# Modulated dual attention with routed experts, then two multi-branch mixing layers

A Trainium2 kernel in Tile, and a series of changes to it. Each change is traced through the code, then its result is given.

The sync queue streams weights into `raw` tiles, ScalarE and VectorE split them into high and low `F32R` parts, and TensorE accumulates three products per block in PSUM. The front part computes `mod` from six `ada` groups, two attention branches, the `w_o` projection and the router; the experts and two calls of `layer` follow. Much of the code is written as generators, and `take` and `weave` decide where each step of a generator stands in the code. Tile derives all semaphores from reads and writes and gives each tile a slot of its pool at the first write, in code order within a tag. Inside the router region `manual_schedule` keeps TensorE, VectorE and ScalarE in code order.

## The inputs

The reference program's inputs, by name, type and shape:

~~~text
x: float32 [1, 256, 1024]
c: float32 [1, 1024]
positions: int32 [1, 256]
rel_bias: float32 [32, 4]
w_ada: float32 [1, 1024, 6144]
b_ada: float32 [1, 6144]
norm1_g: float32 [1, 1024]
w_in: float32 [1, 1024, 2208]
mla_cq_g: float32 [1, 384]
w_uq: float32 [1, 384, 768]
mla_ckv_g: float32 [1, 256]
w_ukv: float32 [1, 256, 1024]
mla_q_g: float32 [1, 96]
mla_k_g: float32 [1, 96]
diff_q_g: float32 [1, 64]
diff_k_g: float32 [1, 64]
lambda_q1: float32 [1, 64]
lambda_k1: float32 [1, 64]
lambda_q2: float32 [1, 64]
lambda_k2: float32 [1, 64]
diff_subln_g: float32 [1, 128]
w_o: float32 [1, 1024, 1024]
norm2_g: float32 [1, 1024]
w_rg: float32 [1, 1024, 4]
b_rg: float32 [1, 4]
w_re: float32 [1, 1024, 16]
b_re: float32 [1, 16]
w_gate: float32 [1, 16, 1024, 512]
w_up: float32 [1, 16, 1024, 512]
w_down: float32 [1, 16, 512, 1024]
meta_2: float32 [16, 1024]
w_in_2: float32 [2, 1024, 17424]
conv_a_2: float32 [2, 3, 1024]
ssd_conv_w_2: float32 [2, 4, 2048]
ssd_conv_b_2: float32 [2, 2048]
ssd_dt_bias_2: float32 [2, 16]
ssd_a_log_2: float32 [2, 16]
ssd_d_2: float32 [2, 16]
ssd_norm_2: float32 [2, 1024]
w_branch_2: float32 [2, 4, 1024, 1024]
w_out_2: float32 [2, 1024, 1024]
w_ffn_in_2: float32 [2, 1024, 5632]
w_ffn_out_2: float32 [2, 2816, 1024]
norm_mix_pre_2: float32 [2, 1024]
norm_mix_post_2: float32 [2, 1024]
norm_ffn_pre_2: float32 [2, 1024]
norm_ffn_post_2: float32 [2, 1024]
~~~

## The kernel

This version passes the check below. Parts that the changes do not touch are left out, as marked.

~~~python
import math
from contextlib import ExitStack
import numpy as np
import concourse.bass as bass
import concourse.bacc as bacc
import concourse.tile as tile
from concourse import mybir
from concourse._compat import with_exitstack
from concourse.bass_utils import run_bass_kernel_spmd as _run
F32 = mybir.dt.float32
F32R = mybir.dt.float32r
BF16 = mybir.dt.bfloat16
I32 = mybir.dt.int32
AF = mybir.ActivationFunctionType
ALU = mybir.AluOpType
AX = mybir.AxisListType
P = 128
D = 1024
KD = D // P
SEQ = 256
META = 16
T2 = SEQ + META
EPS = 1e-6
NEG = -1e30
NEXP = 16
DFF = 2816
KFF = DFF // P
def _chunks(w, per):
    k, f = w.shape
    kt, mt = k // P, f // P
    a = w.reshape(kt, P, mt // per, per, P).transpose(2, 1, 3, 0, 4)
    return np.ascontiguousarray(a).reshape(mt // per, P, per * kt * P)
def _rowsets(w, per):
    k, f = w.shape
    a = w.reshape(k // P // per, per, P, f).transpose(0, 2, 1, 3)
    return np.ascontiguousarray(a).reshape(k // P // per, P, per * f)
def _cols(v):
    return np.ascontiguousarray(v.reshape(-1, P).T)
ROPE4 = np.concatenate([np.arange(16), 16 + np.arange(16), 16 + np.arange(16), np.arange(16)])
QROWS = np.concatenate([np.arange(64), 64 + ROPE4])
QROWS2 = np.concatenate([64 + ROPE4, np.arange(64)])
KPE = np.concatenate([np.arange(32), np.arange(32), ROPE4[32:], ROPE4[32:]])
C1 = {}
C2 = {}
CC = {}
def _pack_cols(parts, index):
    at = 0
    out = []
    for name, a in parts:
        assert a.shape[0] == P and a.ndim == 2, name
        index[name] = (at, a.shape[1])
        at += a.shape[1]
        out.append(a)
    return np.ascontiguousarray(np.concatenate(out, axis=1))
def _rows(a, n=P):
    r = np.zeros((n, a.shape[1]), a.dtype)
    r[: a.shape[0]] = a
    return r
def _consts():
# ... lines 60 to 92 left out
    thrc = np.tile(np.array(thr, f32), 4)[:, None]
# ... lines 94 to 105 left out
    for h in range(4):
        lg = np.log(1.0 - 2.0 ** (-5.0 - h))
        c = np.arange(T2)
        full = np.where(c[None, :] >= p[:, None], np.exp(lg * np.maximum(c[None, :] - p[:, None], 0)), 0.0) / 16.0
        dec.append(full.astype(f32))
    m16 = _rows(np.where(np.arange(16)[None, :] < np.arange(16)[:, None], NEG, 0.0).astype(f32))
# ... lines 112 to 114 left out
def pack(i):
# ... lines 116 to 130 left out
    parts = c1 + [
# ... lines 132 to 135 left out
        ("kg", np.tile(kg[:64], 2)[:, None]), ("kpg", kg[64:][KPE][:, None]),
        ("dqg", np.tile(f["diff_q_g"][0], 2)[:, None]), ("dkg", np.tile(f["diff_k_g"][0], 2)[:, None]),
# ... lines 138 to 167 left out
    def mix(*ws):
        return np.stack([a.reshape(D, -1, P) for a in ws], axis=2).reshape(D, -1)
# ... lines 170 to 187 left out
        def heads(*ws):
            return np.concatenate([a.reshape(D, 4, -1) for a in ws], axis=2).reshape(D, -1)
# ... lines 190 to 202 left out
def kernel_body(ctx, tc, a, out, dbg=None):
    nc = tc.nc
    ET = mybir.EngineType
    PS = bass.MemoryType.PSUM
    const = ctx.enter_context(tc.tile_pool(name="const", bufs=1))
    wp = ctx.enter_context(tc.tile_pool(name="wp", bufs=3))
    sp = ctx.enter_context(tc.tile_pool(name="sp", bufs=3))
    hp = ctx.enter_context(tc.tile_pool(name="hp", bufs=1))
    mp = ctx.enter_context(tc.tile_pool(name="mp", bufs=1))
    act = nc.scalar.activation
    V = nc.vector
    def mm(o, l, r, start, stop):
        nc.tensor.matmul(o, l, r, start=start, stop=stop, skip_group_check=True)
    def stt(o, in0, s, in1, op0, op1):
        V.scalar_tensor_tensor(o, in0, s, in1, op0, op1)
    def show(name, ap):
        if dbg is not None and name in dbg:
            nc.sync.dma_start(dbg[name], ap)
    def hold(tag):
        return hp.tile([P, KD, T2], F32, name=tag, tag=tag)
    def raw_in(src, w=2048):
        raw = wp.tile([P, 2048], F32, name="raw", tag="raw")
        nc.sync.dma_start(raw[:, :w], src)
        return raw
    def split(s, n_el, pool=None):
        wh = (pool or sp).tile([P, 1024], F32R, name="wh", tag="wh")
        wl = (pool or sp).tile([P, 1024], F32R, name="wl", tag="wl")
        act(wh[:, :n_el], s, AF.Copy)
        V.tensor_sub(wl[:, :n_el], s, wh[:, :n_el].bitcast(F32))
        return wh, wl
    def wstream(src, kt, per, n):
        unit = max(1, 8 // kt)
        def units():
            for ci in range(n):
                raw = raw_in(src[ci], per * kt * P)
                for u in range(0, per, unit):
                    nu = min(unit, per - u)
                    n_el = nu * kt * P
                    yield nu, split(raw[:, u * kt * P:u * kt * P + n_el], n_el)
        def wk(w_, m):
            return lambda k: w_[:, (m * kt + k) * P:(m * kt + k + 1) * P]
        for nu, (wh, wl) in units():
            for m in range(nu):
                yield wk(wh, m), wk(wl, m)
    def acc_fm(ps, wh, wl, kt, xh, xl, k0=0, start=True, stop=True, cols=None):
        c = cols or slice(0, P)
        for k in range(kt):
            mm(ps, wh(k)[:, c], xh[k0 + k], start and k == 0, False)
            mm(ps, wh(k)[:, c], xl[k0 + k], False, False)
        for k in range(kt):
            mm(ps, wl(k)[:, c], xh[k0 + k], False, stop and k == kt - 1)
    def tok_rows(pss, src, per, xh, xl):
        kt = len(xh)
        for c in range(kt // per):
            raw = raw_in(src[c], per * 512)
            for u in range(per // 2):
                wh, wl = split(raw[:, u * 1024:(u + 1) * 1024], 1024)
                for i in range(2):
                    k, f = c * per + u * 2 + i, slice(i * 512, i * 512 + 512)
                    for j, ps in enumerate(pss):
                        t = slice(j * P, (j + 1) * P)
                        mm(ps, xh[k][:, t], wh[:, f], k == 0, False)
                        mm(ps, xh[k][:, t], wl[:, f], False, False)
                        mm(ps, xl[k][:, t], wh[:, f], False, k == kt - 1)
                yield
    nc.scalar.preload_act_table_set("natural_log_exp_and_others")
    ident = const.tile([P, P], F32, name="ident")
    nc.sync.dma_start(ident, a["ident"])
    ones = const.tile([P, P], F32, name="ones")
    nc.gpsimd.memset(ones, 1.0)
    nones = const.tile([P, P], F32, name="nones")
    nc.gpsimd.memset(nones, -1.0)
    eps = const.tile([P, 1], F32, name="eps")
    nc.gpsimd.memset(eps, EPS)
    identb = const.tile([P, P], BF16, name="identb")
    V.tensor_copy(identb, ident)
    def mk_hilo(pool, tag):
        def f(src, w):
            hi = pool.tile([P, T2], F32R, name=tag, tag=tag)[:, :w]
            lo = pool.tile([P, T2], F32R, name=tag, tag=tag)[:, :w]
            act(hi, src, AF.Copy)
            V.tensor_sub(lo, src, hi.bitcast(F32))
            return hi, lo
        return f
    def mk_rstd(scr):
        def f(ps, w, n, parts=P):
            r = scr(w, parts)
            act(r, ps, AF.Ln, scale=1.0 / n, bias=eps[:parts])
            act(r, r, AF.Exp, scale=-0.5)
            return r
        return f
    def sigm(scr, ps, w, eng=None):
        e = scr(w)
        act(e, ps, AF.Exp, scale=-1.0)
        (eng or V).tensor_scalar(e, e, 1e18, 1.0, ALU.min, ALU.add)
        act(e, e, AF.Ln)
        act(e, e, AF.Exp, scale=-1.0)
        return e
    mod = mp.tile([P, 48], F32, name="mod")
    cs = mp.tile([P, 8], F32, name="cs")
    cls = []
    for l in range(2):
        cl = mp.tile([P, a["cl"].shape[2]], F32, name=f"cl{l}")
        cls.append(cl)
    gate = mp.tile([P, 2, 16], F32, name="gate")
    sel = mp.tile([P, 2, 16], F32, name="sel")
    cnt = mp.tile([1, 1], I32, name="cnt")
    x1 = []
    moe = ExitStack()
    hm = moe.enter_context(tc.tile_pool(name="hm", bufs=1))
    def hbig(n):
        return hm.tile([P, 1024], F32R, name=f"hb{n}", tag=f"hb{n}")
    front = ExitStack()
    fp = front.enter_context(tc.tile_pool(name="fp", bufs=1))
    fs = front.enter_context(tc.tile_pool(name="fs", bufs=8))
    fw = front.enter_context(tc.tile_pool(name="fw", bufs=2))
    f2 = front.enter_context(tc.tile_pool(name="f2", bufs=4))
    ff = front.enter_context(tc.tile_pool(name="ff", bufs=6))
    fb = front.enter_context(tc.tile_pool(name="fb", bufs=4))
    fa = front.enter_context(tc.tile_pool(name="fa", bufs=2))
    pg = front.enter_context(tc.tile_pool(name="pg", bufs=2, space=PS))
    py = front.enter_context(tc.tile_pool(name="py", bufs=4, space=PS))
    pn = front.enter_context(tc.tile_pool(name="pn", bufs=1, space=PS))
    pb = front.enter_context(tc.tile_pool(name="pb", bufs=1, space=PS))
    def scr(w, parts=P):
        return fs.tile([P, 384], F32, name="s", tag="s")[:parts, :w]
    def fsc(w, parts=P):
        return ff.tile([P, SEQ], F32, name="f", tag="f")[:parts, :w]
    def keep(tag, w=SEQ, dt=F32):
        return fp.tile([P, w], dt, name=tag, tag=tag)
    def psg(w=512):
        return pg.tile([P, 512], F32, name="g", tag="g")[:, :w]
    def psy(w=512):
        return py.tile([P, 512], F32, name="y", tag="y")[:, :w]
    def psn(w=512):
        return pn.tile([P, 512], F32, name="n", tag="n")[:, :w]
    def psb(w=512):
        return pb.tile([P, 512], F32, name="b", tag="b")[:, :w]
    def khilo(tag, src, w=SEQ, big=None):
        t = keep(big or tag, 2 * w, F32R)
        hi, lo = t[:, :w], t[:, w:]
        act(hi, src, AF.Copy)
        V.tensor_sub(lo, src, hi.bitcast(F32))
        return hi, lo
    def sumsq(srcs, w, sc_, lhs=None):
        ps = psn(w)
        for n, s in enumerate(srcs):
            q = sc_(w)
            act(q, s, AF.Square)
            mm(ps, lhs if lhs is not None else ones, q, n == 0, n == len(srcs) - 1)
        return ps
    rstd_f = mk_rstd(fsc)
    rstd_s = mk_rstd(scr)
    ct, cv = mp.tile([P, 8], F32, name="ct"), mp.tile([P, 8], F32, name="cv")
# ... lines 357 to 361 left out
    half2 = fp.tile([P, 2, P], F32, name="half2")
# ... lines 363 to 365 left out
    onez = fp.tile([P, 15], F32, name="onez")
    nc.gpsimd.memset(onez, 0.0)
    nc.gpsimd.memset(onez[:, 7:8], 1.0)
    csz = fp.tile([P, KD, 15], F32, name="csz")
    nc.gpsimd.memset(csz, 0.0)
    V.tensor_copy(csz[:, :, 7], cs)
    def ada(group, eng):
        ps = psb(P)
        held = []
        for n, (ci, e) in enumerate(eng):
            if e is not None and group < 2:
                raw = raw_in(a["w_ada"][group * 4 + ci])
            else:
                raw = fw.tile([P, 2048], F32, name="araw", tag="araw")
                nc.sync.dma_start(raw, a["w_ada"][group * 4 + ci])
            rv = raw.rearrange("p (m k c) -> p m k c", m=2, k=KD)
            if e is not None:
                accu = fa.tile([P, 2, P], F32, name="accu", tag="accu")
                if e is V:
                    V.tensor_scalar(accu, rv[:, :, 0], cs[:, 0:1], None, ALU.mult)
                    for k in range(1, KD):
                        stt(accu, rv[:, :, k], cs[:, k:k + 1], accu, ALU.mult, ALU.add)
                else:
                    for m in range(2):
                        e.tensor_tensor(rv[:, m], rv[:, m], cs.unsqueeze(2).to_broadcast([P, KD, P]), ALU.mult)
                    e.tensor_tensor(rv[:, :, 0:4], rv[:, :, 0:4], rv[:, :, 4:8], ALU.add)
                    e.tensor_tensor(rv[:, :, 0:2], rv[:, :, 0:2], rv[:, :, 2:4], ALU.add)
                    e.tensor_tensor(accu, rv[:, :, 0], rv[:, :, 1], ALU.add)
                held.append((ci, accu))
            else:
                for m in range(2):
                    c = ci * 2 + m
                    for k in range(KD):
                        first = not any(q is None for _, q in eng[:n])
                        mm(ps[:8], csz[:, k, 7 - c:15 - c], rv[:, m, k], first and m == 0 and k == 0, False)
            if n < 3:
                yield
        for n, (ci, accu) in enumerate(held):
            for m in range(2):
                c = ci * 2 + m
                mm(ps[:8], onez[:, 7 - c:15 - c], accu[:, m], False, n == len(held) - 1 and m == 1)
        rows = fp.tile([8, P], F32, name="rows", tag="rows")
        V.tensor_copy(rows, ps[:8])
        cp = psb(8)
        nc.tensor.transpose(cp, rows, ident[:8, :8])
        s = slice(group * 8, group * 8 + 8)
        V.tensor_tensor(mod[:, s], cp, k1("b_ada")[:, s], ALU.add)
        yield
    def chain(*gs):
        for g in gs:
            yield from g
    def take(g, n):
        for _ in range(n):
            next(g, None)
    def mcol(group):
        return mod[:, group * 8:group * 8 + 8]
    c1 = fp.tile([P, a["c1"].shape[1]], F32, name="c1")
    def k1(n):
        s, w = C1[n]
        return c1[:, s:s + w]
    G_ = nc.gpsimd
    late = ((0, G_), (1, None), (2, V), (3, None))
    adas = chain(ada(0, ((0, None), (1, V), (2, None), (3, V))), ada(1, ((0, None), (1, V), (2, None), (3, V))), *[ada(n, late) for n in range(2, 5)], ada(5, tuple((n, None) for n in range(4))))
    posi = fp.tile([P, 320], I32, name="posi")
    nc.scalar.dma_start(posi, a["pos"])
    nc.scalar.dma_start(c1, a["c1"])
    posf = fp.tile([P, 320], F32, name="posf")
    V.tensor_copy(posf, posi)
    take(adas, 3)
    xall = hold("h")
    nc.sync.dma_start(xall[:, :, META:], a["xT"])
    x = [xall[:, k, META:] for k in range(KD)]
    take(adas, 5)
    iota = const.tile([P, SEQ], F32, name="iota")
    nc.scalar.dma_start(iota, a["iota"])
    for l in range(2):
        nc.scalar.dma_start(cls[l], a["cl"][l])
    m_att = fp.tile([P, 384], BF16, name="m_att")
    nc.gpsimd.tensor_copy(m_att, k1("m_att"))
    sh1, sc1, g1, sh2, sc2, g2 = [mcol(n) for n in range(6)]
    colA = mp.tile([P, 16], F32, name="colA")
# ... lines 447 to 479 left out
    for r0, cc in ((64, slice(0, SEQ)), (0, slice(SEQ, 2 * SEQ))):
        act(csq[r0:r0 + 32, cc], csk[0:32], AF.Copy)
        act(csq[r0 + 32:r0 + 64, cc], csk[64:96], AF.Copy)
    dps = psb(4)
    mm(dps, k1("step")[:32], k1("relb")[:32], True, True)
    delta = mp.tile([P, 4], F32, name="delta")
    V.tensor_copy(delta, dps)
    dblk = mp.tile([P, 4, 4], F32, name="dblk")
    V.tensor_tensor(dblk, k1("kblk").unsqueeze(2).broadcast_to([P, 4, 4]), delta.unsqueeze(1).broadcast_to([P, 4, 4]), ALU.mult)
    dpart, dres = [], dblk.rearrange("p k h -> p (k h)")
    for n in range(3):
        d = mp.tile([P, 16], BF16, name=f"dp{n}")
        V.tensor_copy(d, dres)
        if n < 2:
            r = mp.tile([P, 16], F32, name=f"dr{n}")
# ... lines 495 to 497 left out
    thr = fp.tile([P, 64], F32, name="thr")
    V.tensor_scalar(thr, posf[:, SEQ:], k1("thr"), None, ALU.subtract)
    bias = fp.tile([P, 384, 4], F32, name="bias")
    def bias_gen():
        for qt, n in ((0, 0), (1, 0), (1, 1)):
            bps = psb().rearrange("p (k h) -> p k h", h=4)
            for g in range(32):
                gk = n * 32 + g
                sm = fb.tile([P, P], BF16, name="sm", tag="sm", bufs=8)
# ... lines 507 to 519 left out
    def diff_proj():
        pss = [psy(), psy()]
        yield from tok_rows(pss, a["w_dv"], 4, hh, hl)
        for j in range(2):
            act(dvt[j], pss[j], AF.Copy)
        for m in range(4):
            for lst, col, nm in ((dqs, "dqg", "dq"), (dks, "dkg", "dk")):
                ps = psg(SEQ)
                acc_fm(ps, *next(st), KD, hh, hl)
                r = rstd_f(sumsq([ps], SEQ, fsc, k1("blk64")), SEQ, 64)
                t = keep(f"{nm}{m}")
# ... lines 531 to 535 left out
    for m in range(5):
        ps = psg(SEQ)
        acc_fm(ps, *next(st), KD, hh, hl)
        t = keep(f"cqkv{m}")
        act(t, ps, AF.Copy)
        take(biases, 2)
        (cqs if m < 3 else ckvs).append(t)
    def normed(tag, ts, n, cols):
# ... lines 544 to 552 left out
    ckh, ckl = normed("ckv", ckvs, 256, k1("ckv"))
    ps = psg(SEQ)
    acc_fm(ps, *next(st), KD, hh, hl)
    sqt = fsc(SEQ)
    act(sqt[:32], ps[:32], AF.Square)
# ... lines 558 to 562 left out
    stt(kp, ps, k1("kpg"), csk, ALU.mult, ALU.mult)
    take(dproj, 1)
    take(biases, 2)
    yps = psn(SEQ)
    mm(yps, k1("ysum"), kp, True, True)
# ... lines 568 to 570 left out
    def fs2():
        return f2.tile([P, 2, SEQ], F32, name="f2", tag="f2")
    st2 = wstream(a["w_uk"], 2, 4, 1)
    ks = []
    for m in range(4):
        ps = psg(SEQ)
        acc_fm(ps, *next(st2), 2, ckh, ckl)
        q = fsc(SEQ)
        act(q, ps, AF.Square)
        take(dproj, 1)
        sps = psn().rearrange("p (i t) -> p i t", i=2)
        for i in range(2):
# ... lines 583 to 587 left out
        for i in range(2):
# ... lines 589 to 592 left out
            ks.append(t)
        take(biases, 3)
    mvt = [keep(f"mv{j}", 512) for j in range(2)]
    pss = [psg(), psg()]
    for _ in tok_rows(pss, a["w_uv"], 2, ckh, ckl):
        pass
    for j in range(2):
        act(mvt[j], pss[j], AF.Copy)
    def softmax_rows(s, o, scale):
        mx = fb.tile([P, 8], F32, name="mx", tag="mx")
# ... lines 603 to 610 left out
    def pT_of(pm):
        ps = psy(384)
        for n in range(3):
            nc.tensor.transpose(ps[:, n * P:(n + 1) * P], pm[:, n * P:(n + 1) * P], ident)
        t = scr(384)
        act(t, ps, AF.Copy)
        return t
# ... lines 618 to 620 left out
    def mla_q():
        ps = psg().rearrange("p (i t) -> p i t", i=2)
        for i in range(2):
            acc_fm(ps[:, i], *next(st2), 3, cqh, cql, start=i == 0)
        q = fs2()
        act(q, ps, AF.Square)
# ... lines 627 to 638 left out
    def mla_a(h):
        s = psy(384)
        mm(s, identb, m_att, True, False)
        mm(s[:, 0:128], qs[h][:, 0:128], ks[h][:, 0:128], False, False)
        mm(s[:, 128:384], qs[h][:, 128:256], ks[h], False, True)
        pm = scr(384)
        return pm, softmax_rows(s, pm, 96 ** -0.5)
# ... lines 646 to 648 left out
    for h in range(8):
# ... lines 650 to 654 left out
        if h % 2:
            take(dproj, 1)
        else:
            take(adas, 1)
        take(dproj if h < 3 else adas, 1 if h < 7 else 0)
        for c, rd in rds:
            V.tensor_scalar(pm[:, c], pm[:, c], rd, None, ALU.mult)
        t = pT_of(pm)
        if h % 2 == 0:
            ops = psy(SEQ)
        o = ops[64 * (h % 2):64 * (h % 2) + 64]
        mm(o[:, 0:128], mvt[0][:, h * 64:h * 64 + 64], t[:, 0:128], True, True)
        mm(o[:, 128:256], mvt[0][:, h * 64:h * 64 + 64], t[:, 128:256], True, False)
        mm(o[:, 128:256], mvt[1][:, h * 64:h * 64 + 64], t[:, 256:384], False, True)
        if h % 2:
# ... lines 670 to 673 left out
            cat_l.append(lo)
    take(dproj, 12)
    take(biases, 24)
    lq = mp.tile([64, 2], F32, name="lq")
    lm = k1("lam")[:64].rearrange("p (m n) -> p m n", n=2)
# ... lines 679 to 681 left out
    le = mp.tile([P, 2], F32, name="le")
    act(le, lps, AF.Exp)
    nlam = mp.tile([P, 1], F32, name="nlam")
    stt(nlam, le[:, 1:2], -(0.8 - 0.6), le[:, 0:1], ALU.add, ALU.subtract)
    def diff_a(h):
        pms = []
        for m in range(2):
            r_ = slice(64 * m, 64 * m + 64)
            s = psy(384)
            mm(s[:, 0:128], dqs[h][r_, 0:128], dks[h][r_, 0:128], True, True)
            mm(s[:, 128:384], dqs[h][r_, 128:256], dks[h][r_], True, True)
# ... lines 693 to 698 left out
    for h in range(4):
        (p0, r0), (p1_, r1) = nxt
        if h + 1 < 4:
            nxt = diff_a(h + 1)
        take(adas, 1)
        for n in range(2):
            c, rd = r1[n]
            V.tensor_scalar(p1_[:, c], p1_[:, c], rd, nlam, ALU.mult, ALU.mult)
            stt(p0[:, c], p0[:, c], r0[n][1], p1_[:, c], ALU.mult, ALU.add)
        t = pT_of(p0)
        o = psy(SEQ)
        vs = slice(h * P, h * P + P)
        mm(o[:, 0:128], dvt[0][:, vs], t[:, 0:128], True, True)
        mm(o[:, 128:256], dvt[0][:, vs], t[:, 128:256], True, False)
        mm(o[:, 128:256], dvt[1][:, vs], t[:, 256:384], False, True)
        take(adas, 1)
        r = rstd_s(sumsq([o], SEQ, scr), SEQ, P)
        f = scr(SEQ)
        stt(f, o, k1("subln"), r, ALU.mult, ALU.mult)
        act(f, f, AF.Copy, scale=0.8)
        hi, lo = khilo(f"od{h}", f, big=f"qp{h}")
        cat_h.append(hi)
        cat_l.append(lo)
    stt(colA[:, 8:], sc2, 1.0, k1("norm2"), ALU.add, ALU.mult)
    st = wstream(a["w_o"], KD, 2, 4)
    nps = psn(SEQ)
    xm = hold("m")
    for m in range(KD):
        ps = psg(SEQ)
        acc_fm(ps, *next(st), KD, cat_h, cat_l)
        t = xm[:, m, :SEQ]
        stt(t, ps, g1[:, m:m + 1], x[m], ALU.mult, ALU.add)
        q = scr(SEQ)
        act(q, t, AF.Square)
        mm(nps, ones, q, m == 0, m == KD - 1)
        x1.append(t)
        show(f"x1_{m}", t)
    rs = rstd_s(nps, SEQ, D)
    ht = [[hbig(2 * q + i).rearrange("p (j c) -> p j c", j=2) for i in range(2)] for q in range(2)]
    lg = psb(40).rearrange("p (j c) -> p j c", j=2)
    pre = [raw_in(a["w_moe"][0, c]) for c in range(3)]
    reg = ExitStack()
    reg.enter_context(tc.manual_schedule(engines={ET.PE, ET.DVE, ET.Activation}))
    take(adas, 1)
    for k in range(KD):
        t, u = scr(SEQ), x[k]
        stt(t, x1[k], colA[:, 8 + k:9 + k], rs, ALU.mult, ALU.mult)
        act(u, t, AF.Identity, bias=sh2[:, k:k + 1])
        for j in range(2):
            mm(lg[:, j], u[:, j * P:(j + 1) * P], k1("wr")[:, k * 20:(k + 1) * 20], k == 0 and j == 0, k == KD - 1)
    def ht_gen():
        for g in range(2):
            for j in range(2):
                ps = psy()
                for k in range(4):
                    nc.tensor.transpose(ps[:, k * P:(k + 1) * P], x[g * 4 + k][:, j * P:(j + 1) * P], ident)
# ... lines 755 to 760 left out
    rt = mp.tile([P, 2, 20], F32, name="rt")
    V.tensor_tensor(rt, lg, k1("bias20").unsqueeze(1).broadcast_to([P, 2, 20]), ALU.add)
    w = mp.tile([P, 2, 96], F32, name="rw")
    f4 = k1("first4").unsqueeze(1)
    def b4(c):
        return c.unsqueeze(len(c.shape)).broadcast_to(list(c.shape) + [4])
    def top(src, mxc, oh, tmp, tm):
        f = f4 if len(src.shape) == 3 else f4.unsqueeze(1)
        yield V.tensor_reduce(mxc, src, AX.X, ALU.max)
        yield V.tensor_tensor(tmp, src, b4(mxc), ALU.is_equal)
        yield V.tensor_tensor(tmp, tmp, f.broadcast_to(list(src.shape)), ALU.mult)
        yield V.tensor_reduce(tm, tmp, AX.X, ALU.max)
        yield V.tensor_tensor(oh, tmp, b4(tm), ALU.is_equal)
    def grp(n):
        return w[:, :, n:n + 16].rearrange("p j (g e) -> p j g e", g=4)
# ... lines 776 to 781 left out
    for _ in cg:
        next(ce)
    take(hts, 1)
    take(adas, 1)
    V.tensor_tensor(gex, g4, b4(gm), ALU.subtract)
    act(gex, gex, AF.Exp)
    stt(e2, oh1, -3e38, e16, ALU.mult, ALU.add)
    take(hts, 1)
    take(adas, 1)
    ce = top(e2, v2, oh2, tq, te)
    take(ce, 2)
    V.tensor_reduce(gsum, gex, AX.X, ALU.add)
    take(ce, 3)
    both = e2
    V.tensor_tensor(both, oh1, oh2, ALU.add)
    V.tensor_tensor(v2, v2, v1, ALU.subtract)
    msk = mp.tile([P, 2, 16], F32, name="msk")
    V.tensor_tensor(msk.rearrange("p j (g e) -> p j g e", g=4), b4(ohg), both, ALU.mult)
    act(v2, v2, AF.Exp)
    take(hts, 2)
    pp = psb(48)
    mm(pp[:, 0:16], k1("stri"), msk[:, 0], True, True)
    mm(pp[:, 16:32], k1("stri"), msk[:, 1], True, False)
    mm(pp[:, 16:32], ones, msk[:, 0], False, True)
    mm(pp[:, 32:48], ones, msk[:, 0], True, False)
    mm(pp[:, 32:48], ones, msk[:, 1], False, True)
    stt(v1, v2, 1.0, gsum.unsqueeze(2).broadcast_to([P, 2, 4]), ALU.add, ALU.mult)
    V.reciprocal(v1, v1)
    V.tensor_tensor(v2, v2, v1, ALU.mult)
    V.tensor_tensor(oh1, oh1, b4(v1), ALU.mult)
    V.tensor_tensor(oh2, oh2, b4(v2), ALU.mult)
    V.tensor_tensor(oh1, oh1, oh2, ALU.add)
    V.tensor_tensor(gate.rearrange("p j (g e) -> p j g e", g=4), b4(ohg), oh1, ALU.mult)
    stt(sel, pp[:, 0:32].rearrange("p (j e) -> p j e", j=2), 1.0, msk, ALU.add, ALU.mult)
    V.tensor_scalar(sel, sel, -1.0, None, ALU.add)
    V.tensor_reduce(w[0:1, 0, 0:1], pp[0:1, 32:48], AX.X, ALU.max)
    routed = V.tensor_copy(cnt, w[0:1, 0, 0:1])
    take(adas, 1)
    reg.close()
    front.close()
    def experts(s0, pre, early):
        mo = ExitStack()
        q = "r" if s0 else "e"
        e1 = mo.enter_context(tc.tile_pool(name=q + "1", bufs=1 if s0 else 2))
        e2_ = mo.enter_context(tc.tile_pool(name=q + "2", bufs=2 if s0 else 3))
        wr_ = mo.enter_context(tc.tile_pool(name=q + "w", bufs=1 if s0 else 5))
        pyb = mo.enter_context(tc.tile_pool(name=q + "y", bufs=1, space=PS))
        pge = mo.enter_context(tc.tile_pool(name=q + "g", bufs=3, space=PS))
        pne = mo.enter_context(tc.tile_pool(name=q + "n", bufs=1, space=PS))
        def esc(w=512):
            return e2_.tile([P, 512], F32, name="es", tag="es")[:, :w]
        def peg():
            return pge.tile([P, 512], F32, name="g", tag="g")
        def pen():
            return pne.tile([P, 512], F32, name="n", tag="n")
        def chunk(e, c):
            if s0:
                raw = wr_.tile([P, 2048], F32, name="raw", tag="raw")
                nc.sync.dma_start(raw, a["w_moe"][e, c])
                return raw
            if pre:
                return pre.pop(0)
            return raw_in(a["w_moe"][e, c])
        yb = [pyb.tile([P, 2, SEQ], F32, name=f"yb{i}") for i in range(4)]
        def gather(p):
            G = e1.tile([P, 2, 2 * P], F32R, name="G", tag="G")
# ... lines 848 to 850 left out
            xg = [e1.tile([P, KD, 2 * P], F32R, name=f"xg{q}", tag=f"xg{q}") for q in range(2)]
# ... lines 852 to 864 left out
        def place(e, st):
            G = st["G"]
# ... lines 867 to 871 left out
            GT = e1.tile([P, SEQ], F32R, name="GT", tag="GT", bufs=1 if s0 else 3)
            act(GT, ps[:, :SEQ], AF.Copy)
            gs = e1.tile([P, 1], F32, name="gs", tag="gs", bufs=1 if s0 else 3)
# ... lines 875 to 877 left out
        def gemm(ps, e, c0, nch, lhs, side=None):
            n = nch * 4
            for c in range(nch):
                raw = chunk(e, c0 + c)
                for u in range(2):
                    wh, wl = early.pop((e, c0 + c, u), None) or split(raw[:, u * 1024:(u + 1) * 1024], 1024, wr_)
                    for i in range(2):
                        k = c * 4 + u * 2 + i
                        f = slice(i * 512, i * 512 + 512)
                        mm(ps, lhs[0][:, k], wh[:, f], k == 0, False)
                        mm(ps, lhs[0][:, k], wl[:, f], False, False)
                        mm(ps, lhs[1][:, k], wh[:, f], False, k == n - 1)
                    if side is not None:
                        next(side, None)
        def gate_up(e, st, side=None):
            g = peg()
# ... lines 894 to 902 left out
        def het(e, st):
# ... lines 904 to 907 left out
            st["het"] = [e1.tile([P, 4, P], F32R, name=f"het{q}", tag=f"het{q}") for q in range(2)]
# ... lines 909 to 912 left out
        def down(e, st, side):
            Y = [e1.tile([P, 1024], F32R, name=f"Y{q}", tag=f"Y{q}") for q in range(2)]
            for i in range(2):
                d = peg()
                gemm(d, e, 4 + i, 1, st["het"], side)
                f = slice(i * 512, i * 512 + 512)
                act(Y[0][:, f], d, AF.Copy, scale=st["gs"])
                stt(Y[1][:, f], d, st["gs"], Y[0][:, f].bitcast(F32), ALU.mult, ALU.subtract)
            st["Y"] = Y
        def scatter(e, st):
            for m in range(KD):
                for q in range(2):
                    mm(yb[m // 2][:, m % 2], st["Y"][q][:, m * P:(m + 1) * P], st["GT"], e == 0 and m % 2 == 0 and q == 0,
                       e == NEXP - 1 and q == 1)
                if m % 2:
                    yield
        def run(g):
            for _ in g:
                pass
# ... lines 932 to 941 left out
        else:
            def weave(*gs):
                for g in gs:
                    next(g, None)
                    yield
            run(gather(0))
            none = iter(())
            for e in range(NEXP + 1):
# ... lines 950 to 953 left out
                if here:
                    gu = gate_up(e, sts[e], w)
                    next(gu)
                run(w)
                if e % 2 == 0:
# ... lines 959 to 965 left out
                if here:
                    sts[e]["side"] = w
                    next(gu)
                run(w)
                if e % 2:
# ... lines 971 to 991 left out
    gn = ctx.enter_context(tc.tile_pool(name="gn", bufs=16))
    ga = ctx.enter_context(tc.tile_pool(name="ga", bufs=24))
    gy = ctx.enter_context(tc.tile_pool(name="gy", bufs=32))
    NB_ = T2 - P
    bs = ctx.enter_context(tc.tile_pool(name="bs", bufs=8))
    bf = ctx.enter_context(tc.tile_pool(name="bf", bufs=6))
    vp = ctx.enter_context(tc.tile_pool(name="vp", bufs=2))
    xp = ctx.enter_context(tc.tile_pool(name="xp", bufs=2))
    c2p = ctx.enter_context(tc.tile_pool(name="c2p", bufs=1))
    pg2 = ctx.enter_context(tc.tile_pool(name="pg2", bufs=3, space=PS))
    py2 = ctx.enter_context(tc.tile_pool(name="py2", bufs=4, space=PS))
    pn2 = ctx.enter_context(tc.tile_pool(name="pn2", bufs=1, space=PS))
    def gen(w=T2):
        return ga.tile([P, T2], F32, name="a", tag="a")[:, :w]
    def scr(w, parts=P):
        return bs.tile([P, T2 + NB_], F32, name="s", tag="s")[:parts, :w]
    def fsc(w, parts=P):
        return bf.tile([P, T2], F32, name="f", tag="f")[:parts, :w]
    def psg(w=512):
        return pg2.tile([P, 512], F32, name="g", tag="g")[:, :w]
    def psy(w=512):
        return py2.tile([P, 512], F32, name="y", tag="y")[:, :w]
    def psn(w=512):
        return pn2.tile([P, 512], F32, name="n", tag="n")[:, :w]
# ... lines 1016 to 1020 left out
    def sumsq(srcs, w, sc_):
        ps = psn(w)
        for n, s in enumerate(srcs):
            q = sc_(w)
            act(q, s, AF.Square)
            mm(ps, ones, q, n == 0, n == len(srcs) - 1)
        return ps
    def sumsq2(srcs, w):
        qs_ = [scr(w) for _ in srcs]
        for q, s in zip(qs_, srcs):
            act(q, s, AF.Square)
        nc.gpsimd.tensor_tensor(qs_[0], qs_[0], qs_[1], ALU.add)
        ps = psn(w)
        mm(ps, ones, qs_[0], True, True)
        return ps
    c2 = c2p.tile([P, a["c2"].shape[1]], F32, name="c2")
    nc.scalar.dma_start(c2, a["c2"])
    def k2(n):
        s, w = CC[n]
        return c2[:, s:s + w]
    masks = {}
    for n in ("m_st", "m_ca", "m_c"):
        wd = a[n].shape[1]
        masks[n] = c2p.tile([P, wd], BF16, name=n)
# ... lines 1045 to 1047 left out
    KA, KB, KC = slice(0, P), slice(P, 2 * P), slice(2 * P, T2)
    NB = T2 - P
    selc = c2p.tile([48, 16], F32R, name="selc")
    act(selc, k2("selc")[:48], AF.Copy)
    def layer(l, hs):
        first = l == 0
        q0 = 0 if first else META
        TQ = T2 - q0
# ... lines 1056 to 1058 left out
        def kc(n, m=None):
            s, w = C2[n]
            return cl[:, s:s + w] if m is None else cl[:, s + m:s + m + 1]
        rs = rstd_s(sumsq(hs, T2, scr), T2, D)
        xh, xl, xt = [], [], {}
        with tc.manual_schedule(engines={ET.DVE}):
            for k in range(KD + 2):
                if k < KD:
                    xt[k] = scr(T2)
                    stt(xt[k], hs[k], kc("nmp", k), rs, ALU.mult, ALU.mult)
                    xh.append(gn.tile([P, T2], F32R, name="n", tag="n"))
                    act(xh[k], xt[k], AF.Copy)
                if k >= 2:
                    xl.append(gn.tile([P, T2], F32R, name="n", tag="n"))
# ... lines 1073 to 1075 left out
        def proj(st, w=T2, q=False):
            ps = psg(w)
            acc_fm(ps, *next(st), KD, xhq if q else xh, xlq if q else xl)
            return ps
        def softplus(z, w, parts=P):
            u = scr(w, parts)
            act(u, z, AF.Abs)
            act(u, u, AF.Exp, scale=-1.0)
            act(u, u, AF.Ln, bias=1.0)
            o = scr(w, parts)
            stt(o, z, 0.0, u, ALU.max, ALU.add)
            return o
# ... lines 1088 to 1091 left out
        def gated(n):
            last = n == 2
            yh, yl = [t[0] for t in ys[n]], [t[1] for t in ys[n]]
            for m in range(KD):
# ... lines 1096 to 1098 left out
                pu = psg(TQ)
                acc_fm(pu, *next(gst), KD, yh, yl)
                if n == 1:
                    t = mg_[:, m, :TQ]
# ... lines 1103 to 1110 left out
        wdh = mp.tile([P, KD * 16], F32R, name="wdh", tag="wdh")
        wdl = mp.tile([P, KD * 16], F32R, name="wdl", tag="wdl")
        act(wdh, kc("wdt"), AF.Copy)
        V.tensor_sub(wdl, kc("wdt"), wdh.bitcast(F32))
        ea = mp.tile([16, 1], F32, name="ea", tag="ea")
        act(ea, kc("alog")[:16], AF.Exp)
        tmS = mp.tile([P, 2, 2, 16], F32, name="tmS", tag="tmS")
        tm0 = mp.tile([16, 32], F32, name="tm0", tag="tm0")
        nac = mp.tile([P, 32], F32, name="nac", tag="nac")
        acs = mp.tile([48, T2], F32R, name="acs", tag="acs")
        M0 = mp.tile([16, 16, 16], F32, name="M0", tag="M0")
        nac0 = mp.tile([16, 16], F32, name="nac0", tag="nac0")
# ... lines 1123 to 1126 left out
        def ssd_pre():
            nc.gpsimd.memset(acs.bitcast(F32), 0.0)
            ps = psg(T2)
            acc_fm(ps[:16], lambda k: wdh[:, k * 16:(k + 1) * 16], lambda k: wdl[:, k * 16:(k + 1) * 16], KD, xh, xl, cols=slice(0, 16))
            dtr = scr(T2, 16)
# ... lines 1132 to 1136 left out
            yield
            ps = psy(64).rearrange("p (v s h) -> p v s h", v=2, s=2)
            for s, sl in enumerate((KA, KB)):
                nc.tensor.transpose(ps[:, 0, s], dt[:, sl], ident[:16, :16])
                nc.tensor.transpose(ps[:, 1, s], aa[:, sl], ident[:16, :16])
            V.tensor_copy(tmS, ps)
            ps = psy(32)
            nc.tensor.transpose(ps[:16, 0:16], dt[:, KC], ident[:16, :16])
            nc.tensor.transpose(ps[:16, 16:32], aa[:, KC], ident[:16, :16])
            V.tensor_copy(tm0, ps[:16])
            yield
            ps = psy(32)
            mm(ps[:, 0:16], k2("tri"), ams[0], True, False)
            mm(ps[:, 16:32], k2("tri"), ams[1], False, False)
            mm(ps[:, 16:32], ones, ams[0], False, True)
            V.tensor_scalar(nac, ps, -1.0, None, ALU.mult)
            ps = psy(T2)
            mm(ps[:16, KA], ams[0], k2("tri"), True, False)
            mm(ps[:16, KB], ams[1], k2("tri"), False, False)
# ... lines 1156 to 1163 left out
            yield
            ps = psy(272)
            mm(ps[:16, 0:256], ones[:16, :16], rt.rearrange("p h l -> p (h l)"), True, False)
            mm(ps[:16, 256:272], tri16, a0, False, True)
# ... lines 1168 to 1183 left out
        def gate_silu(st):
            ps = proj(st, TQ, True)
            t = gen(TQ)
            sg = sigm(fsc, ps, TQ)
            V.tensor_tensor(t, sg, ps, ALU.mult)
            return t
        ys[1] = []
        ssd = {}
        def ssd_proj(g):
            r = ssd[g] = []
            for m in (2 * g, 2 * g + 1, 8 + g, 12 + g):
                r.append(conv_silu(m))
                yield
            for j in range(2):
                r.append(gate_silu(st1))
                yield
        def hx(t):
            return t.rearrange("p (h e) -> p h e", h=4)
        def ssd_mix(g):
# ... lines 1203 to 1205 left out
            xd = xp.tile([P, 2, 256], F32, name="xd", tag="xd")
            ps = psy().rearrange("p (s e) -> p s e", s=2)
            for s, sl in enumerate((KA, KB)):
                for n in range(2):
# ... lines 1210 to 1212 left out
            x0 = xp.tile([16, 256], F32, name="x0", tag="x0")
            ps = psy(256)
            for n in range(2):
                nc.tensor.transpose(ps[:16, n * P:(n + 1) * P], xs_[n][:, KC], ident)
            V.tensor_tensor(hx(x0), hx(ps[:16]), dt0[:, hsl].unsqueeze(2).broadcast_to([16, 4, 64]), ALU.mult)
            yield
            ps = psy(W2 + META)
            mm(ps[:, :TQ], b_[:, KA], c_[:, tq], True, False)
            mm(ps[:, TQ:W2], b_[:, KB], c_[:, P:], False, False)
# ... lines 1222 to 1227 left out
            def decay(h):
                bb = psy(W2)
                mm(bb[:, :P - q0], identb, masks["m_ca"][:, q0:], True, False)
                mm(bb[:, TQ:TQ + P], identb, masks["m_ca"], False, False)
# ... lines 1232 to 1234 left out
                M = scr(W2)
# ... lines 1236 to 1246 left out
            for j in range(2):
                yp = psy(TQ)
                for i in range(2):
                    h = 2 * j + i
# ... lines 1251 to 1267 left out
        def weave(main, side):
            for _ in main:
                next(side, None)
            for _ in side:
                pass
# ... lines 1273 to 1275 left out
        def v_rows(st, evac):
            for g in range(2):
                vf = []
                for m in range(4):
                    ps = proj(st)
                    t = fsc(T2)
                    act(t, ps, AF.Copy)
                    vf.append(t)
                    yield
                for s, sl in enumerate((KA, KB)):
                    ps = psy()
                    for n, t in enumerate(vf):
                        nc.tensor.transpose(ps[:, n * P:(n + 1) * P], t[:, sl], ident)
                    evac(g, s, ps)
                ps = psy()
                for n, t in enumerate(vf):
                    nc.tensor.transpose(ps[:16, n * P:(n + 1) * P], t[:, KC], ident)
                evac(g, 2, ps[:16])
        st3 = wstream(a[f"sb{l}"], KD, 2, 12)
        sv = [vp.tile([P, 1024], F32, name="v", tag="v") for _ in range(2)]
        sv0 = mp.tile([P, 2, P], F32, name="sv0", tag="sv0")
        def evac3(g, s, ps):
            if s < 2:
                act(sv[s][:, g * 512:(g + 1) * 512], ps, AF.Copy)
            else:
                for j in range(4):
                    act(sv0[32 * j:32 * j + 16, g], ps[:, j * P:(j + 1) * P], AF.Copy)
# ... lines 1303 to 1316 left out
        def sb_mix(g):
            qk = sb.pop(g)
            zs, sps, ws = {}, {}, {}
            def scores(j):
                q, k = qk[j]
                z = zs[j] = psy(W2)
                mm(z[:, :P - q0], identb, masks["m_st"][:, q0:], True, False)
                mm(z[:, TQ:TQ + P], identb, masks["m_st"], False, False)
                mm(z[:, :TQ], k[:, KA], q, False, False)
                mm(z[:, TQ:], k[:, KB], q[:, oB:], False, False)
                sps[j] = softplus(z, W2)
# ... lines 1328 to 1337 left out
            def values(j):
                h, w = g * 4 + j, ws.pop(j)
                rj = slice(32 * j, 32 * j + 16)
                es_ = slice(h * P, (h + 1) * P)
                o = psy(TQ)
                mm(o, sv[0][:, es_], w[:, :TQ], True, False)
                mm(o[:, oB:], sv[1][:, es_], w[:, TQ:], False, False)
# ... lines 1345 to 1348 left out
                ys[3].append(hilo_y(t, TQ))
            z0 = psy(META)
            mm(z0, identb, masks["m_c"], True, False)
            for j in range(4):
                mm(z0[32 * j:32 * j + 16], qk[j][1][:, KC], qk[j][0][:, oC:], False, False)
            sp0 = mp.tile([P, META], F32, name=f"sp0_{g}", tag=f"sp0_{g}")
            w0 = mp.tile([P, META], F32, name=f"w0_{g}", tag=f"w0_{g}")
# ... lines 1356 to 1377 left out
        rv = [vp.tile([P, 1024], F32, name="v", tag="v") for _ in range(2)]
        rv0 = c2p.tile([16, 1024], F32, name="rv0", tag="rv0")
        def evac2(g, s, ps):
            np_ = ps.shape[0]
            mu = mp.tile([P, 2], F32, name="mu", tag=f"mu{s}")
            V.tensor_reduce(mu[:np_], ps.rearrange("p (h e) -> p h e", h=2), AX.X, ALU.add)
            V.tensor_scalar(mu[:np_], mu[:np_], -1.0 / 256, None, ALU.mult)
            for j in range(2):
                r = 2 * g + j
                o = (rv[s] if s < 2 else rv0)[:, r * 256:(r + 1) * 256]
                act(o, ps[:, j * 256:(j + 1) * 256], AF.Identity, bias=mu[:np_, j:j + 1])
# ... lines 1389 to 1406 left out
        def ret_proj(r):
            rq = yield from rope(TQ, tq, True)
            rk = yield from rope(T2, slice(0, T2), False)
            gs = []
            for e in range(2):
                gs.append(gate_silu(st2))
                yield
            ret[r] = rq, rk, gs
        def ret_mix(r):
            rq, rk, gs = ret.pop(r)
            z = psy(W2 + META)
            for k in range(2):
                mm(z[:, :TQ], rk[k][:, KA], rq[k], k == 0, False)
# ... lines 1420 to 1430 left out
            for e in range(2):
                es_ = slice(r * 256 + e * P, r * 256 + e * P + P)
                o = psy(TQ)
                mm(o, rv[0][:, es_], A[:, :TQ], True, False)
                mm(o[:, oB:], rv[1][:, es_], A[:, TQ:], False, False)
# ... lines 1436 to 1507 left out
        def mixes():
            for m in range(KD):
                ps = psg(TQ)
                acc_fm(ps, *next(st), KD, mh, ml)
                yield ps
        fh, fl = [], []
        nf = psn(TQ)
        def feed(n, t):
            hi, lo = [gn.tile([P, T2], F32R, name="n", tag="n")[:, :TQ] for _ in range(2)]
# ... lines 1517 to 1561 left out
def build(arrays, dbg=()):
    nc = bacc.Bacc("TRN2", target_bir_lowering=False, num_devices=1)
    a = {n: nc.dram_tensor(f"in_{n}_dram", list(v.shape), mybir.dt.from_np(v.dtype), kind="ExternalInput").ap()
         for n, v in arrays.items()}
    out = nc.dram_tensor("out_0_dram", [P, KD, SEQ], F32, kind="ExternalOutput").ap()
    d = {n: nc.dram_tensor(f"dbg_{n}", list(s), F32, kind="ExternalOutput").ap() for n, s in dict(dbg).items()}
# ... lines 1568 to 1572 left out
def kernel(**inputs):
    arrays = pack(inputs)
    nc = build(arrays)
    r = _run(nc, [{f"in_{n}_dram": v for n, v in arrays.items()}], core_ids=[0])
    o = np.asarray(r.results[0]["out_0_dram"])
    return np.ascontiguousarray(o.transpose(2, 1, 0).reshape(1, SEQ, D))
~~~

## The check

Each version is built for the chip and then run in the instruction-level simulator with its race detector on. The run must end, and the outputs must be finite and agree with the reference within bounds. A version can fail by a data race (a PSUM bank conflict among them), a semaphore race, a deadlock, NaN or inf, wrong values, a read of memory that it has not written, or a refusal by the build. The simulator fills memory that was never written with NaN and refuses most reads of bytes that still belong to an earlier tile. Tile gives a tile its slot at its first write; tiles of one tag take their slots in the order in which the code first writes them, while other ready work may be reordered; a deadlock over slots is found when the kernel is built.

## Change 1, to the kernel above

~~~diff
--- before.py
+++ after.py
@@ -711,7 +711,6 @@
         mm(o[:, 0:128], dvt[0][:, vs], t[:, 0:128], True, True)
         mm(o[:, 128:256], dvt[0][:, vs], t[:, 128:256], True, False)
         mm(o[:, 128:256], dvt[1][:, vs], t[:, 256:384], False, True)
-        take(adas, 1)
         r = rstd_s(sumsq([o], SEQ, scr), SEQ, P)
         f = scr(SEQ)
         stt(f, o, k1("subln"), r, ALU.mult, ALU.mult)
@@ -735,7 +734,7 @@
         show(f"x1_{m}", t)
     rs = rstd_s(nps, SEQ, D)
     ht = [[hbig(2 * q + i).rearrange("p (j c) -> p j c", j=2) for i in range(2)] for q in range(2)]
-    lg = psb(40).rearrange("p (j c) -> p j c", j=2)
+    lg = psg(40).rearrange("p (j c) -> p j c", j=2)
     pre = [raw_in(a["w_moe"][0, c]) for c in range(3)]
     reg = ExitStack()
     reg.enter_context(tc.manual_schedule(engines={ET.PE, ET.DVE, ET.Activation}))
@@ -799,7 +798,7 @@
     V.tensor_tensor(msk.rearrange("p j (g e) -> p j g e", g=4), b4(ohg), both, ALU.mult)
     act(v2, v2, AF.Exp)
     take(hts, 2)
-    pp = psb(48)
+    pp = psg(48)
     mm(pp[:, 0:16], k1("stri"), msk[:, 0], True, True)
     mm(pp[:, 16:32], k1("stri"), msk[:, 1], True, False)
     mm(pp[:, 16:32], ones, msk[:, 0], False, True)
~~~

The change drops one `take(adas, 1)` from the loop that follows `diff_a`, and allocates `lg` and `pp` with `psg` instead of `psb`. Two things are to be checked: whether the remaining `take` calls write every group of `mod` before `colA` and later code read it, and whether `lg`, `pp` and the `psb` tiles of `ada` each get a slot in the order of the `manual_schedule` region.

`ada` yields four times per group, three times after a chunk and once after writing `mod[:, s]`, so six groups make 24 steps. The printed takes give 3 + 5, then 8 in `for h in range(8)` (four on even `h`, four for `h` 3 to 6), and now 4 in the `diff_a` loop: 20. Groups 2, 3 and 4 end at steps 12, 16 and 20, ahead of the `colA[:, 8:]` line that reads `sc2`. The region holds four more takes, so `ada(5)` writes the `g2` columns before `front.close()`.

`ada(5)` first writes its `psb` tile in step 21, before the matmuls into `lg`. Its reader `V.tensor_copy(rows, ps[:8])` stands in step 24, after `routed`, so the one `pb` slot is occupied throughout routing. `lg` and `pp` now use `pg`, with `bufs=2`. The earlier `w_o` tiles there are read before `rs`, which the operands of `lg` need. `lg` and `pp` therefore have a slot each, and `cp` follows the `rows` copy. Neither `pb` nor `pg` makes an instruction of the region wait on a later one.

Verdict: it passes the check.

Result: the version passed the check.

## Change 2, to the kernel above

This one passes the check and is taken as given; a later change starts from it.

~~~diff
--- before.py
+++ after.py
@@ -1283,11 +1283,11 @@
                     vf.append(t)
                     yield
                 for s, sl in enumerate((KA, KB)):
-                    ps = psy()
+                    ps = psg()
                     for n, t in enumerate(vf):
                         nc.tensor.transpose(ps[:, n * P:(n + 1) * P], t[:, sl], ident)
                     evac(g, s, ps)
-                ps = psy()
+                ps = psg()
                 for n, t in enumerate(vf):
                     nc.tensor.transpose(ps[:16, n * P:(n + 1) * P], t[:, KC], ident)
                 evac(g, 2, ps[:16])
~~~

## Change 3, on top of change 2

~~~diff
--- before.py
+++ after.py
@@ -711,7 +711,6 @@
         mm(o[:, 0:128], dvt[0][:, vs], t[:, 0:128], True, True)
         mm(o[:, 128:256], dvt[0][:, vs], t[:, 128:256], True, False)
         mm(o[:, 128:256], dvt[1][:, vs], t[:, 256:384], False, True)
-        take(adas, 1)
         r = rstd_s(sumsq([o], SEQ, scr), SEQ, P)
         f = scr(SEQ)
         stt(f, o, k1("subln"), r, ALU.mult, ALU.mult)
~~~

The change removes the second `take(adas, 1)` from the loop that follows `diff_a`, so that later steps of `adas` are traced further on. Two things are to be checked: whether `psb`'s single slot can pass between the tiles of `ada`, `lg` and `pp` in the order that `manual_schedule` fixes, and whether the `sc2` columns of `mod` are written before `colA[:, 8:]` is computed from them.

Each `ada` group takes four steps, 24 in all. The printed takes before the `diff_a` loop give 3 + 5 + 8 = 16, and the loop now adds 4, so `ada(5)` is untouched at step 20. Its steps fall on the four `take(adas, 1)` calls inside the region. `lg = psb(40)` is called earlier, but a slot goes to the first write: step 21 writes the `psb` tile of `ada(5)` before any matmul into `lg`.

`pb` has `bufs=1`, so the first matmul into `lg` waits for that tile. Its release needs `V.tensor_copy(rows, ps[:8])` in step 24, which needs the matmuls of steps 22 to 24. On TensorE those stand after the matmuls into `lg`, and on VectorE the copy stands after `V.tensor_tensor(rt, lg, ...)`. The circle is closed with one slot and two tiles. `pp = psb(48)` meets the same tile before step 24, but `lg` comes first.

The `sc2` columns belong to group 4, written at step 20 before `colA[:, 8:]`, so that place holds. The build cannot place the router's first logit matmul.

Verdict: it deadlocks.

Result: the version deadlocked.

~~~text
DeadlockException: Deadlock detected!
Tile h_9722 (needed by I-9723, InstDMACopy from kernel.py::983) is waiting for a slot of tag 'h' (without tag= or offset=, a tile's tag is its name) of pool 'hp' (bufs=1); all of that tag's slots are held by h_195.
Tile araw_2896 (needed by I-2897, InstDMACopy from kernel.py::380) is waiting for a slot of tag 'araw' (without tag= or offset=, a tile's tag is its name) of pool 'fw' (bufs=2); all of that tag's slots are held by araw_2808, araw_2836.
Tile b_2708 (needed by I-2739, InstMatmult from kernel.py::215) is waiting for a slot of tag 'b' (without tag= or offset=, a tile's tag is its name) of pool 'pb' (bufs=1); all of that tag's slots are held by b_2717.
[cut]
~~~

## Change 4, on top of change 1

~~~diff
--- before.py
+++ after.py
@@ -425,7 +425,7 @@
         return c1[:, s:s + w]
     G_ = nc.gpsimd
     late = ((0, G_), (1, None), (2, V), (3, None))
-    adas = chain(ada(0, ((0, None), (1, V), (2, None), (3, V))), ada(1, ((0, None), (1, V), (2, None), (3, V))), *[ada(n, late) for n in range(2, 5)], ada(5, tuple((n, None) for n in range(4))))
+    adas = chain(ada(0, ((0, None), (1, V), (2, None), (3, V))), ada(1, ((0, None), (1, V), (2, None), (3, V))), *[ada(n, late) for n in range(2, 6)])
     posi = fp.tile([P, 320], I32, name="posi")
     nc.scalar.dma_start(posi, a["pos"])
     nc.scalar.dma_start(c1, a["c1"])
@@ -711,6 +711,7 @@
         mm(o[:, 0:128], dvt[0][:, vs], t[:, 0:128], True, True)
         mm(o[:, 128:256], dvt[0][:, vs], t[:, 128:256], True, False)
         mm(o[:, 128:256], dvt[1][:, vs], t[:, 256:384], False, True)
+        take(adas, 1)
         r = rstd_s(sumsq([o], SEQ, scr), SEQ, P)
         f = scr(SEQ)
         stt(f, o, k1("subln"), r, ALU.mult, ALU.mult)
~~~

The change gives `ada(5)` the `late` engine assignment and restores the second `take(adas, 1)` in the loop that follows `diff_a`. Two things are to be checked: whether the `araw` and `accu` slots of `fw` and `fa` are freed in time for the steps of `ada(5)`, and whether `ada(5)` sums all four chunks into `ps` and writes the `g2` columns of `mod` before they are read.

`ada(5)` has group number 5, so `e is not None and group < 2` is false and all four chunks load into `araw`, with `bufs=2`. Each chunk is read only inside its own step, by `G_`, `V` or the matmuls, so no `araw` has a reader that stands after the load of the next one. `accu` has two slots; chunks 0 and 2 take one each, and those of `ada(4)` were folded in step 20, before `ada(5)` begins. Both pools suffice.

In `late` the first chunk with `None` is `n = 1`, so one matmul there has start set; for `n = 3`, `first` is false. Chunks 1 and 3 add 16 matmuls each. `held` holds chunks 0 and 2, whose four matmuls with `onez` start nothing and add the remaining rows, so `ps[:8]` carries all eight.

The takes come to 3 + 5 + 8 + 8 = 24, and step 24 falls in the last pass of the `diff_a` loop. It copies `ps`, transposes through `cp` and writes `mod[:, 40:48]`, all before the router. `lg` and `pp` use `psg`, so `pb` passes from `ps` to `cp` freely.

Verdict: it passes the check.

Result: the version passed the check.
